# A change to a kernel

A Trainium2 kernel in raw Bass. Each change is traced through the code before it is run; then its result is given, and at the end why.

## The inputs

From the reference program:

~~~python
D_MODEL = 1024
BATCH = 1
SEQ = 1024
DEPTH = 1
HEAD_DIM = 64
D_MIX = D_MODEL
D_ATTN = D_MIX // 2
D_SGU = D_MIX - D_ATTN
N_ATTN_HEADS = D_ATTN // HEAD_DIM
N_SGU_GROUPS = D_SGU // HEAD_DIM
SGU_GROUP_DIM = D_SGU // N_SGU_GROUPS
D_IN_PROJ = 3 * D_ATTN + 2 * D_SGU
DILATED_BRANCHES = ((128, 1), (512, 4), (2048, 16))
SGU_CHUNK = 128
D_FF = 4 * D_MODEL
N_REL_BUCKETS = 32
REL_MAX_DISTANCE = 1024
RMS_EPS = 1e-6
LN_EPS = 1e-5
NEG_INF = -1e30
N_HEADS = 8
N_KV_HEADS = 2
ATTN_WIDTH = N_HEADS * HEAD_DIM
CONV_CH = D_MODEL - ATTN_WIDTH
N_IDX_HEADS = 8
IDX_DIM = 64
TOPK_MAX = 256
CONV_K = 31
D_FF_2 = 4 * D_MODEL
ROPE_THETA = 500000.0
Q_BLOCK = 128
EPS = 1e-6
SPLITS = (ATTN_WIDTH, N_KV_HEADS * HEAD_DIM, N_KV_HEADS * HEAD_DIM,
          N_IDX_HEADS * IDX_DIM, IDX_DIM, N_IDX_HEADS, 2 * CONV_CH)
D_IN = ATTN_WIDTH + 4 * N_KV_HEADS * HEAD_DIM // 2 + N_IDX_HEADS * IDX_DIM + IDX_DIM + N_IDX_HEADS + 2 * CONV_CH
_drawn_inputs = setup_inputs
def setup_inputs(seed=0):
    out = dict(first_inputs(seed))
    for name, value in second_inputs(seed + 1).items():
        if name != "x":
            out[name + "_2"] = value
    return out
def setup_inputs(seed=0):
    import zlib
    import numpy as np
    out = dict(_drawn_inputs(seed))
    spreads = {}
    factors = {'sgu_ln_b': 5.699,
     'b_ada_2': 6.038,
     'g_mix_2': 8.0,
     'conv_b_2': 56.694,
     'conv_norm_g_2': 44.689,
     'conv_norm_b_2': 64.0,
     'g_mlp_2': 8.0,
     'g_final_2': 8.408}
    for name, (base, spread) in spreads.items():
        noise = np.random.default_rng([zlib.crc32(name.encode()), seed]).standard_normal(out[name].shape)
        drawn = base * np.exp(spread * noise) if base else spread * noise
        out[name] = __import__('jax').numpy.asarray(drawn.astype(out[name].dtype))
    for name, factor in factors.items():
        out[name] = (out[name] * factor).astype(out[name].dtype)
    return out
~~~

## The kernel

This version passes the check below. Parts that the changes do not touch are left out, as marked.

~~~python
from contextlib import ExitStack
import numpy as np
import concourse.bass as bass
from concourse import mybir
F32 = mybir.dt.float32
F32R = mybir.dt.float32r
U32 = mybir.dt.uint32
U8 = mybir.dt.uint8
I32 = mybir.dt.int32
ACT = mybir.ActivationFunctionType
ALU = mybir.AluOpType
AX = mybir.AxisListType
P = 128
S = 1024
D = 1024
KT_N = D // P
HALF = 512
# ... lines 18 to 26 left out
PAD = 32
LEAD = PAD - (CONV_K - 1)
PHASES = 4
# ... lines 30 to 56 left out
VCOL, _n = {}, 0
for _name, _k in VECS:
    VCOL[_name] = _n
    _n += _k
N_VEC = _n
A_VEC = 16544
# ... lines 63 to 69 left out
A_XH = A_XT + 32768
A_XL = A_XH + 32768
A_R = A_XL + 32768
# ... lines 73 to 89 left out
    for col in range(2 * S):
# ... lines 91 to 98 left out
UP, PAIR = 0, 1
# ... lines 100 to 106 left out
def ffn_units():
    up = lambda n, first=0, end=4: [(UP, n, v) for v in range(first, end)]
# ... lines 109 to 124 left out
RING_UNITS = [(UP, n, v) for n in range(2) for v in range(4)] + FF_UNITS[8:]
# ... lines 126 to 136 left out
    last = {unit[:2]: at for at, unit in enumerate(FF_UNITS)}
    return sorted(last, key=lambda slab: last[slab])
FF_SLABS = ffn_slabs()
# ... lines 140 to 142 left out
    def __init__(self, sem, n=0):
        self.sem, self.n = sem, n
# ... lines 145 to 147 left out
    def wait(self, eng, by=0):
# ... lines 149 to 151 left out
def build(nc, slabs, ada, xT, vecs, lnrow, sgu_wT, rel_bias, positions, consts, hot, outT, dbg=None):
    ctx = ExitStack()
    def at(name, shape, off, dt=F32):
        return nc.alloc_sbuf_tensor_at(name, shape, dt, offset=off)
    def sem(name):
        return ctx.enter_context(nc.semaphore(name))
    vec = at("vec", [P, N_VEC], A_VEC)
    cst = at("cst", [P, N_CONST], A_CONST)
    ident, swap, ones, flip = (cst[:, n * P:(n + 1) * P] for n in range(4))
# ... lines 161 to 171 left out
    XH = at("XH", [P, KT_N, S], A_XH, F32R)
    XL = at("XL", [P, KT_N, S], A_XL, F32R)
# ... lines 174 to 204 left out
    VONE = [at(f"VONE{b}", [P, 2 * NT, P], A_R + 32768 + 8192 * b) for b in range(2)]
    ATTN = [KT[:, 1, :]] + [QT[:, k, :] for k in range(1, 4)]
    UH = at("UH", [P, KT_N, S], A_R, F32R)
    UL = at("UL", [P, KT_N, S], A_R + 32768, F32R)
# ... lines 209 to 216 stand in the diff
    RL = at("RL", [P, RING, UNIT_COLS], A_R + 69632, F32R)
    RH = at("RH", [P, RING, UNIT_COLS], A_WHI + 4096, F32R)
    WSUM = [at(f"WSUM{b}", [P, 4, UNIT_COLS], at_b) for b, at_b in enumerate((A_WHI, A_R + 79872))]
    EARLY_RAW = at("EARLY_RAW", [P, 2, UNIT_COLS], A_WHI + 14336)
    assert A_R + 79872 + 4096 <= nc.sbuf_usable_end and A_WHI + 14336 + 2048 <= A_XT
# ... lines 222 to 263 left out
    CU = at("CU", [P, 4, S + PAD], o); o += 16 * (S + PAD)
    by_phase = lambda t: t.rearrange("p (n q) -> p q n", q=PHASES)
    CUQ = CU[:, :, :].rearrange("p j (q n) -> p j q n", q=PHASES)
    LEAD_N = PAD // PHASES
# ... lines 268 to 274 left out
    assert o <= A_XH
    MASKR = at("MASKR", [P, 3 * P], A_SIG, F32R)
    MK = [at(f"MK{b}", [P, S], at_b, F32R) for b, at_b in enumerate((A_R + 16384, A_SIG))]
# ... lines 278 to 283 stand in the diff
    RB = small("RB", 8)
    var = small("var", NT)
# ... lines 286 to 293 left out
    mod = small("mod", 48)
    scl = small("scl", 16)
    silc = small("silc", 8)
# ... lines 297 to 311 left out
    slab_done = sem("slab_done")
    psum_free = [sem(f"psum_free{b}") for b in range(2)]
# ... lines 314 to 318 left out
    x_hi, x_split = sem("x_hi"), sem("x_split")
# ... lines 320 to 346 left out
    dve_seq, act_seq, pool_seq = sem("dve_seq"), sem("act_seq"), sem("pool_seq")
    xre_loaded = [sem(f"xre_loaded{b}") for b in range(4)]
# ... lines 349 to 355 stand in the diff
    swapped, roped = sem("swapped"), sem("roped")
    raw_copied = sem("raw_copied")
# ... lines 358 to 389 left out
    PE_TILES = 3
# ... lines 391 to 428 left out
    def strip(h, d):
# ... lines 430 to 436 left out
        return bass.AP(tensor=s_.tensor, offset=s_.offset + offs[0], ap=[list(s_.ap[0])] + dims)
    def taken(g):
        return psum_free[g % 2], g // 2 + 2
    def slabs_of(eng, g0, first, last, body):
        pairs = (last - first) // 2
        if pairs >= 2:
            with eng.Fori(0, pairs) as t:
                for j in range(2):
                    g = g0 + first + j
                    body(t * 2 + (first + j), t * 2 + g, g % 2, t + g // 2)
            first += 2 * pairs
# ... lines 448 to 453 stand in the diff
    SQUARES_FROM, STAT_AT, MEANS_AT = len(STEPS) - 8, len(STEPS) - 3, FIRST_STEP + CONV_STEPS + 5
    SPREAD_AT = STAT_AT + 2
    LAST2 = len(UNITS2) - 1
    assert [u for u in range(len(UNITS2)) if last_step[u] + PV_BEHIND >= len(STEPS)] == [LAST2]
# ... lines 458 to 461 left out
    def unit_source(unit):
        kind, n, v = unit
# ... lines 464 to 493 left out
    def _(sp):
        def load(g, b):
            sp.dma_start(raw[b][:, :], slabs[bass.ds(g, 1), :, :].rearrange("a p n -> p (a n)")
                         if not isinstance(g, int) else slabs[g, :, :]).then_inc(raw_loaded[b], 16)
# ... lines 498 to 501 left out
        sp.dma_start(vec[:, :], vecs).then_inc(params_loaded, 16)
# ... lines 503 to 513 left out
        def to_phases(j):
# ... lines 515 to 519 left out
            for q in range(PHASES):
                for g in range(PHASES):
                    sp.dma_start(XP[j % 2][CB * q:CB * (q + 1), g, :], CUQ[CB * g:CB * (g + 1), j, q, :]).then_inc(phases_ready, 16)
# ... lines 523 to 552 left out
        for s in range(1, len(FF_SLABS)):
            kind, n = FF_SLABS[s]
# ... lines 555 to 566 left out
            else:
                cols = slice(HALF * (part % 2), HALF * (part % 2 + 1))
                sp.dma_start(raw[b][:, :].rearrange("p (a n) -> p a n", a=2),
                             slabs[first + 8 + at_n:first + 8 + at_n + 5:4, :, cols].rearrange("a p n -> p a n")).then_inc(raw_loaded[b], 16)
        sp.wait_ge(out_stored, 16 * KT_N)
    @block.gpsimd
    def _(pool):
# ... lines 574 to 580 left out
        pool.wait_ge(x_split, KT_N)
        def load_bias(h):
            src = bass.AP(tensor=tab_spill.tensor, offset=h * N_TABLE + S - 896 - (P - 1),
                          ap=[[1, P], [1, 1920]])
            pool.dma_start(BIAS[h % 2][:, :], src).then_inc(bias_loaded[h % 2], 16)
        def load_strips(h):
            src = bass.AP(tensor=tab_spill.tensor, offset=h * N_TABLE + 2 * S, ap=[[1, P], [N_STRIP, 2], [1, 384]])
            pool.dma_start(STRIP[h % 2][:, :, :], src).then_inc(strip_loaded[h % 2], 16)
        pool.dma_start(SGW[:, :, :], sgu_wT.rearrange("p (g t) -> p g t", g=SGU_G)).then_inc(sgu_loaded, 16)
        for r in range(2):
# ... lines 591 to 596 stand in the diff
        pool.wait_ge(lo_ready, OUT1)
        for b in range(2):
            other = halves(b)[1]
            one = ones[other, :].unsqueeze(1).broadcast_to([DH, NT, P])
            pool.tensor_tensor(QR[b][other, :].rearrange("p (t c) -> p t c", c=P), one, one, ALU.subtract).then_inc(query_pad, 1)
        pool.wait_ge(turned, 16)
        pool.wait_ge(slab_done, 1 + OUT1)
        for b in range(2):
            other = halves(b)[1]
            one = ones[other, :].unsqueeze(1).broadcast_to([DH, NT, P])
# ... lines 607 to 676 left out
        base_xt = [0]
        pool.wait_ge(x_split, 16)
# ... lines 679 to 711 stand in the diff
        pool.wait_ge(xt_ready, 2 * KT_N)
# ... lines 713 to 718 stand in the diff
        pseq.wait(pool)
        for c in (0, 2):
# ... lines 721 to 724 left out
        for n, i in enumerate(range(TOPK_TILE, NT)):
# ... lines 726 to 767 left out
        pool.wait_ge(phases_ready, PHASES_OF_TILE * PE_TILES)
# ... lines 769 to 792 left out
    def _(act):
# ... lines 794 to 797 left out
        def hi(g, b, h):
            act.wait_ge(raw_loaded[b], h * 16 + 16)
            if not (isinstance(g, int) and g < 2):
                act.wait_ge(slab_done, g)
# ... lines 802 to 808 left out
        def square(k, src, wait, sq=SQ):
# ... lines 810 to 836 left out
        act.activation(silc[:, :], vec[:, VCOL["c"]:VCOL["c"] + 8], ACT.Silu).then_inc(silc_ready, 1)
        def to_qk(dst, scale, off):
            def body(m, g, b, h):
                hi_next(g, b, h)
                act.wait_ge(slab_done, g + 2)
                act.activation(dst[:, bass.ds(m + (-off), 1), :].rearrange("p a t -> p (a t)")
                               if not isinstance(m, int) else dst[:, m - off, :],
                               Gf[b], ACT.Copy, scale=scale).then_inc(psum_free[b], 1)
            return body
        def to_tt(func, n0):
            def body(m, g, b, h):
# ... lines 848 to 851 left out
                act.wait_ge(slab_done, g + 2)
                if not (isinstance(m, int) and m - n0 < 2):
                    act.wait_ge(turned, m + (-n0 - 1))
                act.activation(TT[b][:, :], Gf[b], func).then_inc(psum_free[b], 1)
# ... lines 856 to 858 left out
        for m in range(4):
            g = IN1 + S_Q1 + m
            hi_next(g, g % 2, g // 2)
            act.wait_ge(slab_done, g + 2)
            act.activation(QT[:, m, :], Gf[g % 2], ACT.Copy, scale=DH ** -0.5).then_inc(psum_free[g % 2], 1)
# ... lines 864 to 874 left out
        for j in range(4):
# ... lines 876 to 880 left out
            act.wait_ge(slab_done, g + 2)
            act.wait_ge(turned, 8 if j < 2 else 8 + 2 * (j - 1))
            act.activation(TT[g % 2][:, ::-1], Gf[g % 2], ACT.Copy).then_inc(psum_free[g % 2], 1)
# ... lines 884 to 904 left out
        def guard_row(h):
# ... lines 906 to 908 left out
            act.activation(ROW8[h % 2][0:NT, :].rearrange("i (c v) -> i c v", c=4),
                           TP[0][0:NT, 0, 0:P].rearrange("i (v c) -> i c v", c=4), ACT.Copy).then_inc(row_made, 1)
        def sums_copy(h):
# ... lines 912 to 914 left out
            for b in range(2):
                act.activation(OL[h % 2][:, b * HALF:(b + 1) * HALF], TP[1][:, b, :], ACT.Copy).then_inc(sums_out, 1)
# ... lines 917 to 996 left out
        def ffn(g0, which):
            def group(grp, last=False):
                for m in range(16):
                    g, b = g0 + m, (g0 + m) % 2
                    h = grp * 8 + g // 2
                    start = isinstance(grp, int) and grp == 0
                    if start and m == (0 if which else 4):
                        hi(g + 2, b, h + 1)
                    elif not (start and m < (2 if which else 6)):
                        hi(grp * 16 + (g + 1), 1 - b, h + (1 if b else 0))
                    if m < 8:
                        u = grp * 8 + (32 * which + m)
                        if which == 0:
                            if start and m < 4:
                                act.wait_ge(first_scaled, m + 1)
                            else:
                                act.wait_ge(psum_free[b], grp * 8 + (g // 2 + 2))
                            act.activation(RELU[:, :], RELU[:, :], ACT.Square).then_inc(usq_ready, 1)
                        else:
                            act.wait_ge(slab_done, grp * 16 + (g + 2))
                            act.wait_ge(usq_ready, u + 1)
                            act.activation(RELU[:, :], Gf[b], ACT.Relu).then_inc(psum_free[b], 1)
                        act.wait_ge(usq_ready, u + 2)
                        act.activation(UH[:, m, :], (USQ if which else RELU)[:, :], ACT.Copy).then_inc(u_hi, 1)
                        if start and which == 0 and m == 0:
                            first_slab(3)
                    elif last and m > 8:
                        square(m - 9, XT, taken(grp * 16 + g - 1), SQF)
# ... lines 1025 to 1181 left out
        for j in range(4):
            t_hf.wait(act, 1)
            if j >= 2:
                act.wait_ge(x_split, 32 + j - 1)
# ... lines 1186 to 1189 left out
            act.activation(XH[:, 4 + j, :].rearrange("p (n q) -> p n q", q=PHASES), in_time(HC[j % 2][:, :]), ACT.Copy).then_inc(x_hi, 1)
# ... lines 1191 to 1193 left out
        for k in range(4):
            act.activation(XH[:, k, :], QT2[:, k, :], ACT.Copy).then_inc(x_hi, 1)
# ... lines 1196 to 1199 left out
        def unit_high(r):
            kind, n, v = unit = RING_UNITS[r]
# ... lines 1202 to 1239 left out
        def pair_square(p, which):
            m = SQUARED_TILE[2 * p + which]
            act.wait_ge(bank_read, EVICTED_BY[(LAST_PART + p, 6 if which else 5)])
# ... lines 1243 to 1247 left out
        for at_u, (kind, n, v) in enumerate(FF_UNITS):
# ... lines 1249 to 1261 left out
    def _(pe):
        t_sq, t_stat, t_sqr = Tally(sq_used), Tally(stat_ready), Tally(sq_ready)
        t_rstd, t_spread = Tally(rstd_ready), Tally(spread_ready)
        def product(g, b, h, xh, xl, fresh=None, base=0, before_last=None, order=range(KT_N)):
            pe.wait_ge(lo_ready, g + 1)
            pe.wait_ge(psum_free[b], h + 1)
            for at_k, k in enumerate(order):
                if fresh is not None:
                    pe.wait_ge(fresh, base + at_k + 1)
                if before_last and at_k == KT_N - 1:
                    before_last()
                for n, (w, x) in enumerate(((whi, xh), (whi, xl), (wlo, xh))):
                    for half in range(2):
                        last = pe.matmul(G[b][:, half, :], w[b][:, k, :], x[:, k, half * HALF:(half + 1) * HALF],
                                         start=(at_k == 0 and n == 0), stop=(at_k == KT_N - 1 and n == 2))
            last.then_inc(slab_done, 1)
        def product_pair(g, xh, xl, fresh, base, order=range(KT_N)):
            pe.wait_ge(lo_ready, g + 1)
            for one in (g, g + 1):
                pe.wait_ge(psum_free[one % 2], one // 2 + 1)
            for step in range(KT_N + PAIR_LAG):
                if step < KT_N:
                    pe.wait_ge(fresh, base + step + 1)
                for one, at_k in ((g, step), (g + 1, step - PAIR_LAG)):
# ... lines 1286 to 1294 left out
                    if at_k == KT_N - 1:
                        last.then_inc(slab_done, 1)
        def fill(n, g):
            pe.wait_ge(lo_ready, g + 1)
            pe.wait_ge(psum_free[g % 2], g // 2 + 1)
# ... lines 1300 to 1304 left out
        def idle_products(n, k):
            for _ in range(n):
                pe.matmul(TP[1][:, 1, :], XH[:, k, 0:P], XH[:, k, 0:HALF], start=True, stop=True)
# ... lines 1308 to 1345 left out
        def turn(b, h, n, par):
            pe.wait_ge(psum_free[b], h + 2)
            if not (isinstance(n, int) and n < 2):
                pe.wait_ge(turn_out, n + (-1))
            for t in range(NT):
                last = pe.transpose(TP[par][:, t // 4, (t % 4) * P:(t % 4 + 1) * P], TT[b][:, t * P:(t + 1) * P], ident)
            last.then_inc(turned, 1)
        def with_turn(n0):
            def body(m, g, b, h):
                product(g, b, h, XH, XL)
                turn(1 - b, h + (0 if b else -1), m + (-1 - n0), 1 - b)
            return body
        turn(0, 0, 0, 0)
# ... lines 1359 to 1366 stand in the diff
                pe.wait_ge(mixed_ready, 1)
            for g in (2 * m - 26, 2 * m - 25):
                if g >= 2:
                    pe.wait_ge(gated, g - 1)
# ... lines 1371 to 1376 stand in the diff
            pe.wait_ge(psum_free[g % 2], g // 2 + 2)
# ... lines 1378 to 1383 stand in the diff
                last.then_inc(turned, 1)
        turn_values(0)
        for m in range(18, 20):
            product(IN1 + m, m % 2, m // 2, XH, XL)
            turn_values(m - 17)
        turn_values(3)
        def turn_mixed(src, n, base, xbase, between=None):
            for k in range(n):
                if between:
                    between(k)
                if k >= 2:
                    pe.wait_ge(x_split, xbase + k - 1)
# ... lines 1396 to 1417 left out
        def guard_row(h):
            pe.wait_ge(guard_taken, NT * (h + 1))
            pe.matmul(TP[0][0:NT, 0, 0:P], nega[:, NT * (h % 2):NT * (h % 2 + 1)], flip, start=True, stop=True).then_inc(row_ready, 1)
# ... lines 1421 to 1466 left out
        def dilated_attention():
# ... lines 1468 to 1473 left out
            pe.wait_ge(x_split, 12)
# ... lines 1475 to 1495 left out
        dilated_attention()
        product_pair(OUT1, XH, XL, x_split, 8, order=(4, 5, 6, 7, 0, 1, 2, 3))
# ... lines 1498 to 1526 stand in the diff
                group(grp)
            group(GROUPS - 1)
        ffn(FFN1, 0, 16)
        norm(IN2, 24, SSQF, SQF)
        for n in range(3):
            pe.wait_ge(odd_ready, n + 1)
            columns(SQ[1], TP[1], n == 0, False).then_inc(odd_used, 1)
            fill(12, IN2)
        pe.wait_ge(even_used, 4)
        columns(SSQ, TP[1], False, False)
        pe.wait_ge(odd_ready, 4)
        columns(SQ[1], TP[1], False, True).then_inc(odd_used, 1)
# ... lines 1539 to 1541 left out
        def swap_pairs(m):
            g = IN2 + m
            pe.wait_ge(psum_free[g % 2], g // 2 + 2)
# ... lines 1545 to 1550 left out
        for m in range(5):
            g = IN2 + m
            if m == 0:
                product_pair(IN2, XH, XL, x_split, 24)
            elif m > 1:
                product(g, g % 2, g // 2, XH, XL)
            if m:
                swap_pairs(m - 1)
            if m == 1:
                for t in range(NT):
                    last = pe.transpose(TP[1][:, 0, t * 8:t * 8 + 8], T2[0][DH:DH + 8, t * P:(t + 1) * P],
# ... lines 1562 to 1568 stand in the diff
        for i in range(TOPK_TILE, NT):
            for h in range(HEADS):
                at_p = slice((h % 2) * DH, (h % 2 + 1) * DH)
                if n >= 2:
                    pe.wait_ge(idx_relu, n - 1)
                for c in range(0, i + 1, 4):
                    cw = min(4, i + 1 - c) * P
# ... lines 1576 to 1581 stand in the diff
            j, g = divmod(n, PHASES)
            if block == 0:
                pe.wait_ge(band_ready, n + 1)
                pe.wait_ge(phases_ready, PHASES_OF_TILE * (j + 1))
                if n == PHASES:
                    pe.wait_ge(psum_free[(IN2 + 17) % 2], (IN2 + 17) // 2 + 2)
# ... lines 1588 to 1594 left out
        for m in range(5, 19):
            g = IN2 + m
            product(g, g % 2, g // 2, XH, XL)
# ... lines 1598 to 1600 left out
                for block in range(BLOCKS):
                    conv_product(m - 17, block)
            if 6 <= m <= 10:
# ... lines 1604 to 1609 stand in the diff
        def least(p):
            u, j = divmod(p, 4)
            i, r = UNITS2[u]
# ... lines 1613 to 1616 left out
            elif i >= 4:
# ... lines 1618 to 1623 left out
        def scores_by_key2(n):
# ... lines 1625 to 1636 left out
            pe.matmul(out, mask, UNIT[:, :].unsqueeze(1).broadcast_to([P, 4, P]), start=False, stop=True).then_inc(s2_ready, 1)
        def weighted_values2(n):
# ... lines 1639 to 1648 left out
            pe.matmul(TP[1][:, u % 2, :], VO2[r][:, c, :], PT2[n % 4][:, :], start=(c == 0), stop=(c == i)).then_inc(p2_used, 1)
        def conv_means():
            pe.wait_ge(conv_out, OUT_OF_TILE * PE_TILES)
# ... lines 1652 to 1688 left out
        product_pair(OUT2, XH, XL, x_split, 32, order=(4, 5, 6, 7, 0, 1, 2, 3))
# ... lines 1690 to 1694 left out
        def up_unit(n, v):
            b, r = (FFN2 + n) % 2, RING_AT[(UP, n, v)]
            if n < 2 and v == 0:
                pe.wait_ge(lo_ready, FFN2 + n + 1)
                pe.wait_ge(psum_free[b], (FFN2 + n) // 2 + 1)
# ... lines 1700 to 1703 left out
            for j in range(2):
                k = 2 * v + j
                if n == 0:
                    pe.wait_ge(x_split, 40 + k + 1)
# ... lines 1708 to 1734 left out
        for kind, n, v in FF_UNITS:
# ... lines 1736 to 1748 left out
    def _(dve):
# ... lines 1750 to 1753 left out
        t_xt = Tally(xt_ready)
        def seq(ins):
# ... lines 1756 to 1762 stand in the diff
            if isinstance(g, int) and g >= FFN2:
                at_g = slice(4 * (g - FFN2), 4 * (g - FFN2) + 4)
# ... lines 1765 to 1802 left out
        def split_norm(scale, bias, base):
            def low(k):
                dve.wait_ge(x_hi, base + k + 1)
                hi_part = XH[:, k, :].bitcast(F32)
                if bias is None:
                    dve.tensor_tensor(XL[:, k, :], HF[k % 2][:, :], hi_part, ALU.subtract).then_inc(x_split, 1)
                else:
                    dve.scalar_tensor_tensor(out=XL[:, k, :], in0=HF[k % 2][:, :], scalar=bias(k), in1=hi_part,
                                             op0=ALU.add, op1=ALU.subtract).then_inc(x_split, 1)
            for k in range(KT_N):
                if k >= 2:
                    dve.wait_ge(x_split, base + k - 1)
# ... lines 1815 to 1861 left out
        def sgu_affine(r, op):
            last = dve.tensor_tensor(NAT[:, 1, :, :], NAT[:, 1, :, :],
                                     LNG[:, r, :].unsqueeze(1).broadcast_to([P, NT, ATT]), op)
            if r == 0:
                seq(last)
            else:
                last.then_inc(mixed_ready, 1)
        def gate(g):
            dve.wait_ge(mixed_mm, g + 1)
            z = NAT[:, 0, :, g * DH:(g + 1) * DH]
            dve.scalar_tensor_tensor(out=z, in0=TP[g % 2][:, 0, :].rearrange("p (n c) -> p n c", n=NT),
                                     scalar=V("sgu_b", g), in1=z, op0=ALU.add, op1=ALU.mult).then_inc(gated, 1)
        def turned_values(j):
# ... lines 1875 to 1885 stand in the diff
            if m == 11:
                sgu_affine(0, ALU.mult)
            if m == 12:
                sgu_affine(1, ALU.add)
# ... lines 1890 to 1896 left out
        def turned_lo(k0, n, base, xbase, between=None):
            for k in range(n):
# ... lines 1899 to 1902 left out
                dve.tensor_tensor(XL[:, k0 + k, :], TPf[(base + k) % 2], XH[:, k0 + k, :].bitcast(F32),
                                  ALU.subtract).then_inc(x_split, 1)
        def guard(p):
# ... lines 1906 to 1912 left out
            col = NT * (h % 2) + i
            dve.tensor_tensor_reduce(out=JUNK1[:, :], in0=flat(guard_out(p)), in1=BIAS[h % 2][:, 896 - i * P:896 - i * P + S], scale=1.0,
                                     scalar=HIGHEST, op0=ALU.add, op1=ALU.min,
                                     accum_out=nega[:, col:col + 1]).then_inc(guard_taken, 1)
# ... lines 1917 to 1941 left out
        for k in range(4):
# ... lines 1943 to 1945 left out
            dve.tensor_tensor(XL[:, k, :], ATTN[k], XH[:, k, :].bitcast(F32), ALU.subtract).then_inc(x_split, 1)
        for m in range(8):
# ... lines 1948 to 1951 left out
            dve.wait_ge(slab_done, g + 2)
            dve.tensor_copy(ACC[:, m, :], Gf[g % 2]).then_inc(psum_free[g % 2], 1)
        norm(D, RMS_EPS, first=7, between=lambda: lo(FFN1 + 1, (FFN1 + 1) % 2), last_on_pe=True)
        def low_scaled(k):
            dve.wait_ge(x_hi, 16 + k + 1)
            dve.scalar_tensor_tensor(out=XL[:, k, :], in0=XT[:, k, :], scalar=V("g_pre_ffn", k),
                                     in1=XH[:, k, :].bitcast(F32), op0=ALU.mult, op1=ALU.subtract).then_inc(x_split, 1)
        residual(ACC, lambda k: V("g_post_mix", k), 0, low_scaled)
        t_sq.wait(dve, 2)
        dve.tensor_tensor(SSQ[:, :], ACC[:, 0, :], ACC[:, 1, :], ALU.add).then_inc(sq_used, 2)
# ... lines 1962 to 1974 left out
        def angles(m):
# ... lines 1976 to 1988 left out
            if m in (11, 14):
                quarter, tab = (0.25, ANG[0]) if m == 11 else (0.0, ANG[1])
                seq(dve.tensor_scalar(tab[:, :], tab[:, :], float(2 * np.pi * quarter), 3.1415925, ALU.add, ALU.min))
                dve.tensor_scalar(tab[:, :], tab[:, :], -3.1415925, None, ALU.max).then_inc(angle_ready, 1)
        def ffn(g0, which, scale):
            def group(grp, first=False, last=False):
                for m in range(16):
                    g, b = g0 + m, (g0 + m) % 2
                    start = isinstance(grp, int) and grp == 0
                    if start and which == 0 and m < 2:
                        lo(g + 4, b)
                    elif start and m == (0 if which else 4):
# ... lines 2001 to 2012 stand in the diff
                            dve.wait_ge(psum_free[b], g // 2 + 2)
                            if m:
                                dve.wait_ge(u_split, u)
                            dve.tensor_tensor(RELU[:, :], HF[m][:, :], RBS[:, :], ALU.mult).then_inc(first_scaled, 1)
                        elif which == 0:
                            dve.wait_ge(slab_done, grp * 16 + (g + 2))
                            dve.wait_ge(usq_ready, u + 1)
                            if m:
                                dve.wait_ge(u_split, u)
                            dve.scalar_tensor_tensor(out=RELU[:, :], in0=Gf[b], scalar=0.0, in1=RBS[:, :], op0=ALU.max,
                                                     op1=ALU.mult).then_inc(psum_free[b], 1)
                        else:
                            dve.wait_ge(psum_free[b], grp * 8 + (g // 2 + 2))
                            if m:
                                dve.wait_ge(u_split, u)
                            dve.tensor_tensor(USQ[:, :], RELU[:, :], RELU[:, :], ALU.mult).then_inc(usq_ready, 1)
                        dve.wait_ge(usq_ready, u + 2)
# ... lines 2030 to 2032 left out
                    else:
                        if last and m > 8:
                            add_square(m - 9, SQF, SSQF)
                        dve.wait_ge(slab_done, grp * 16 + (g + 2))
# ... lines 2037 to 2040 left out
                        else:
                            ins = dve.scalar_tensor_tensor(out=XT[:, m - 8, :], in0=Gf[b], scalar=scale(m - 8),
                                                           in1=XT[:, m - 8, :], op0=ALU.mult, op1=ALU.add)
                        ins.then_inc(psum_free[b], 1)
                        if last and which == 0:
                            angles(m)
            group(0, first=(which == 0))
            with dve.Fori(1, GROUPS - 1) as grp:
# ... lines 2049 to 2060 stand in the diff
                dve.wait_ge(even_ready, k // 2 + 1)
                if k == 0:
                    dve.tensor_copy(SSQ[:, :], SQ[0][:, :]).then_inc(even_used, 1)
                else:
                    dve.wait_ge(even_used, k // 2)
                    dve.tensor_tensor(SSQ[:, :], SSQ[:, :], SQ[0][:, :], ALU.add).then_inc(even_used, 1)
        residual(XT, lambda k: V("g_post_ffn", k), 2, add_even)
        norm(D, RMS_EPS, first=KT_N, summed=(odd_used, 4))
        dve.wait_ge(mod_ready, 1)
        split_norm(lambda k: scl[:, k:k + 1], lambda k: mod[:, k:k + 1], 24)
        def rope(m, dst):
# ... lines 2072 to 2076 left out
            dve.tensor_tensor(dst, dst, T1[:, :], ALU.add).then_inc(roped, 1)
# ... lines 2078 to 2086 left out
        for i in range(TOPK_TILE, NT):
            sc = SC[:, score_at(i):score_at(i + 1)]
            for h in range(HEADS):
# ... lines 2090 to 2092 left out
                if h == 0:
                    dve.tensor_scalar(sc, r, w, None, ALU.mult).then_inc(idx_added, 1)
                else:
# ... lines 2096 to 2101 stand in the diff
            for r, n in enumerate(which):
                if r >= 2:
                    dve.wait_ge(dve_seq, d.n - 1)
                _, i, sc = tiles[n]
                d.inc(dve.tensor_scalar(JUNK[:, r % 2, 0:P * (i + 1)], sc, level(n), None, op, ALU.add,
# ... lines 2107 to 2159 left out
        def key_low(r, cols=slice(0, S)):
            own = halves(r)[0]
            dve.wait_ge(stack_hi, 2 * r + 2)
            if r:
                dve.wait_ge(slab_done, 1 + OUT2)
            for at_p in halves(r):
                dve.tensor_tensor(KL2[r][at_p, cols], KT2[own, cols], KS2[r][own, cols].bitcast(F32), ALU.subtract).then_inc(stack_lo, 1)
        EARLY = 2 * P
        columns = lambda part: slice(part * EARLY, (part + 1) * EARLY)
        def query_low(r, cols):
            own, other = halves(r)
            dve.wait_ge(stack_hi, 4 + 2 * (cols.start // EARLY) + r + 1)
            dve.tensor_tensor(M2[r][other, :, cols], QT2[own, :, cols], M2[r][own, :, cols].bitcast(F32), ALU.subtract).then_inc(stack_lo, 1)
        def band(n):
# ... lines 2174 to 2177 left out
            if n == PHASES:
                dve.wait_ge(slab_done, 1 + OUT2)
# ... lines 2180 to 2183 left out
            dve.tensor_tensor(band_of(n)[:, :, :], eye[:, :].unsqueeze(1).broadcast_to([P, PHASES * BLOCKS, CB]),
                              WT[j > 0][:, j, g, :].unsqueeze(2).broadcast_to([P, PHASES * BLOCKS, CB]), ALU.mult).then_inc(band_ready, 1)
        bits = list(range(BITS - 1, -1, -1))
        select_sign()
        for _ in range(bits_beside[4]):
            select_bit(bits.pop(0))
        for m in range(5, 19):
# ... lines 2191 to 2198 left out
            if m >= 13 and m % 2 == 1:
                j = (m - 13) // 2
                g = IN2 + m - 1
                dve.wait_ge(psum_free[g % 2], g // 2 + 2)
                dve.tensor_tensor(CUQ[:, j, :, LEAD_N:], CUQ[:, j, :, LEAD_N:], SIG[:, :].rearrange("p (q n) -> p q n", q=PHASES), ALU.mult).then_inc(glu_ready, 1)
# ... lines 2204 to 2210 left out
        dve.wait_ge(psum_free[g % 2], g // 2 + 2)
        dve.tensor_tensor(CU[:, 3, PAD:PAD + S], CU[:, 3, PAD:PAD + S], SIG[:, :], ALU.mult).then_inc(glu_ready, 1)
# ... lines 2213 to 2218 left out
        def least_taken_by(p):
# ... lines 2220 to 2226 left out
            dve.tensor_tensor_reduce(out=JUNK2[:, 0:(i + 1) * P], in0=least_out(p), in1=bias, scale=1.0, scalar=HIGHEST,
                                     op0=ALU.add, op1=ALU.min, accum_out=least_col[:, p:p + 1]).then_inc(least_taken, 1)
# ... lines 2229 to 2231 left out
        def conv_taps(first, end):
            for k in range(first, end):
# ... lines 2234 to 2239 left out
                elif tap < CONV_K - 1:
                    dve.wait_ge(dve_seq, tap_done[j])
                    ins = dve.scalar_tensor_tensor(out=so_far, in0=src, scalar=w, in1=so_far, op0=ALU.mult, op1=ALU.add)
                else:
# ... lines 2244 to 2247 left out
                    ins = dve.scalar_tensor_tensor(out=in_time(YC[:, j, :]), in0=of_time(src), scalar=w, in1=of_time(so_far),
# ... lines 2249 to 2286 left out
        for j in range(4):
            dve.scalar_tensor_tensor(out=YC[:, j, :], in0=TPf[0], scalar=-1.0 / ATT, in1=YC[:, j, :], op0=ALU.mult,
                                     op1=ALU.add).then_inc(conv_centred, 1)
# ... lines 2290 to 2295 left out
        for j in range(4):
            dve.wait_ge(x_hi, 32 + j + 1)
            dve.tensor_tensor(XL[:, 4 + j, :].rearrange("p (n q) -> p n q", q=PHASES), in_time(HC[j % 2][:, :]),
                              XH[:, 4 + j, :].bitcast(F32).rearrange("p (n q) -> p n q", q=PHASES), ALU.subtract).then_inc(x_split, 1)
# ... lines 2300 to 2304 left out
        for k in range(4):
            dve.wait_ge(x_hi, 36 + k + 1)
            dve.tensor_tensor(XL[:, k, :], QT2[:, k, :], XH[:, k, :].bitcast(F32), ALU.subtract).then_inc(x_split, 1)
# ... lines 2308 to 2362 left out
        for at_u, (kind, n, v) in enumerate(FF_UNITS):
# ... lines 2364 to 2372 left out
        norm(D, RMS_EPS, KT_N, SQF, SSQF, first=6, last_on_pe=True)
# ... lines 2374 to 2377 left out
def in_slabs(w, cols=None):
# ... lines 2379 to 2432 left out
        args.append(nc.dram_tensor(name, arrays[name].shape, mybir.dt.from_np(arrays[name].dtype), kind="ExternalInput").ap())
# ... lines 2434 to 2438 left out
~~~

## The check

Each version is built for the chip and then run in the instruction-level simulator with its race detector on. The run must end, and the outputs must be finite and agree with the reference within bounds. A version can fail by a data race, a semaphore race, a deadlock, NaN or inf, wrong values, a read of memory that it has not written, or a refusal by the build. The simulator fills memory that was never written with NaN and refuses most reads of bytes that still belong to an earlier tile.

## Change 1, to the kernel above

~~~diff
--- before.py
+++ after.py
@@ -209,8 +209,8 @@
     RELU = at("RELU", [P, S], A_R + 65536)
     USQ = at("USQ", [P, S], A_R + 65536 + 4096)
     RBS = at("RBS", [P, S], A_R + 65536 + 4096)
-    ADA = [at(f"ADA{b}", [P, KT_N, P], A_R + 65536 + 8192 + 4096 * b) for b in range(2)]
-    RED = [at(f"RED{b}", [P, P], A_R + 65536 + 16384 + 512 * b) for b in range(2)]
+    ADA = [at(f"ADA{b}", [P, KT_N, P], A_R + 65536 + 4096 * b) for b in range(3)]
+    RED = at("RED", [P, 8, P], A_R + 65536 + 12288)
     UOH = at("UOH", [P, PRODUCTS, 2, HALF], A_R, F32R)
     UOL = at("UOL", [P, PRODUCTS, 2, HALF], A_R + 28672, F32R)
     TILE = [at(f"TILE{b}", [P, S], A_R + 57344 + 4096 * b) for b in range(3)]
@@ -278,6 +278,7 @@
     G = [nc.alloc_psum_tensor(f"G{b}", [P, 2, HALF], F32) for b in range(2)]
     TP = [nc.alloc_psum_tensor(f"TP{b}", [P, 2, HALF], F32) for b in range(2)]
     x_spill = nc.dram_tensor("x_spill", [D, S], F32, kind="Internal").ap()
+    red_spill = nc.dram_tensor("red_spill", [8, P, 4 * P], F32, kind="Internal").ap()
     tab_spill = nc.dram_tensor("tab_spill", [HEADS * N_TABLE], F32, kind="Internal").ap()
     tiled = lambda t: t.rearrange("(k p) t -> p k t", p=P)
     xT_v, spill_v, out_v = tiled(xT), tiled(x_spill), tiled(outT)
@@ -349,7 +350,8 @@
     xt_ready = sem("xt_ready")
     spilled, x_back = sem("spilled"), sem("x_back")
     usq_ready, u_hi, u_split = sem("usq_ready"), sem("u_hi"), sem("u_split")
-    ada_loaded = [sem(f"ada_loaded{b}") for b in range(2)]
+    ada_loaded = [sem(f"ada_loaded{b}") for b in range(3)]
+    red_spilled, red_back = sem("red_spilled"), sem("red_back")
     ada_prod, ada_red, mod_col, mod_ready = sem("ada_prod"), sem("ada_red"), sem("mod_col"), sem("mod_ready")
     silc_ready = sem("silc_ready")
     pos_loaded, angle_ready, rope_ready = sem("pos_loaded"), sem("angle_ready"), sem("rope_ready")
@@ -448,6 +450,12 @@
         for m in range(first, last):
             g = g0 + m
             body(m, g, g % 2, g // 2)
+    ADA_FIRST, ADA_LATER = 16, 32
+    ADA_ORDER = [*range(ADA_FIRST, ADA_FIRST + ADA_LATER), *range(ADA_FIRST)]
+    ADA_OF_SLAB = {1: 2, **{m: 3 for m in range(2, 10)}, 10: 1, 11: 2, 12: 3, **{m: 4 for m in range(13, 17)}}
+    assert sum(ADA_OF_SLAB.values()) == len(ADA_ORDER) and sum(ADA_OF_SLAB[m] for m in range(1, 13)) == ADA_LATER
+    def red_back_tile(n):
+        return CU[:, n // 8, PAD + n % 8 * P:PAD + (n % 8 + 1) * P]
     N_HF_BEFORE_OUT = 8 * 3 + 4
     PAIR_LAG = 2
     in_time = lambda t: t.rearrange("p (q n) -> p n q", q=PHASES)
@@ -591,6 +599,23 @@
             pool.dma_start(LNG[:, r, :], lnrow[r:r + 1, :].broadcast_to([P, ATT])).then_inc(sgu_loaded, 16)
         load_bias(0)
         load_bias(1)
+        def ada_load(n):
+            pool.dma_start(ADA[n % 3][:, :, :].rearrange("p k n -> p (k n)"), ada[ADA_ORDER[n], :, :]).then_inc(ada_loaded[n % 3], 16)
+        pool.wait_ge(silc_ready, 1)
+        ada_load(0)
+        ada_load(1)
+        for n in range(len(ADA_ORDER)):
+            pool.wait_ge(ada_loaded[n % 3], 16 * (n // 3 + 1))
+            pool.tensor_tensor(ADA[n % 3][:, :, :], ADA[n % 3][:, :, :],
+                               silc[:, :].unsqueeze(2).broadcast_to([P, KT_N, P]), ALU.mult).then_inc(ada_prod, 1)
+            if n:
+                pool.wait_ge(ada_red, n)
+            if n + 2 < len(ADA_ORDER):
+                ada_load(n + 2)
+            if n % 4 == 0 and 4 <= n <= ADA_LATER:
+                group = n // 4 - 1
+                pool.dma_start(red_spill[group, :, :], RED[:, 4 * (group % 2):4 * (group % 2) + 4, :].rearrange("p a n -> p (a n)")
+                               ).then_inc(red_spilled, 16)
         pool.wait_ge(gated, SGU_G)
         load_strips(0)
         load_strips(1)
@@ -679,33 +704,8 @@
         residual_tiles(xT_v)
         pool.wait_ge(xt_ready, KT_N)
         pool.dma_start(spill_v, XT[:, :, :]).then_inc(spilled, 16)
-        def ada_load(a, b):
-            pool.dma_start(ADA[b][:, :, :].rearrange("p k n -> p (k n)"),
-                           ada[bass.ds(a, 1), :, :].rearrange("a p n -> p (a n)")
-                           if not isinstance(a, int) else ada[a, :, :]).then_inc(ada_loaded[b], 16)
-        pool.wait_ge(x_split, 24)
-        pool.wait_ge(silc_ready, 1)
-        ada_load(0, 0)
-        ada_load(1, 1)
-        with pool.Fori(0, 22) as t:
-            for b in range(2):
-                pool.wait_ge(ada_loaded[b], t * 16 + 16)
-                pool.tensor_tensor(ADA[b][:, :, :], ADA[b][:, :, :],
-                                   silc[:, :].unsqueeze(2).broadcast_to([P, KT_N, P]), ALU.mult).then_inc(ada_prod, 1)
-                pool.wait_ge(ada_red, t * 2 + (1 + b))
-                ada_load(t * 2 + (2 + b), b)
         pool.wait_ge(slab_done, 1 + IN2 - 8)
         pool.dma_start(POSI[:, :], positions.broadcast_to([P, S])).then_inc(pos_loaded, 16)
-        for b in range(2):
-            pool.wait_ge(ada_loaded[b], 16 * 23)
-            pool.tensor_tensor(ADA[b][:, :, :], ADA[b][:, :, :],
-                               silc[:, :].unsqueeze(2).broadcast_to([P, KT_N, P]), ALU.mult).then_inc(ada_prod, 1)
-            pool.wait_ge(ada_red, 45 + b)
-            ada_load(46 + b, b)
-        for b in range(2):
-            pool.wait_ge(ada_loaded[b], 16 * 24)
-            pool.tensor_tensor(ADA[b][:, :, :], ADA[b][:, :, :],
-                               silc[:, :].unsqueeze(2).broadcast_to([P, KT_N, P]), ALU.mult).then_inc(ada_prod, 1)
         pool.wait_ge(spilled, 16)
         pool.wait_ge(slab_done, 1 + IN2)
         residual_tiles(spill_v)
@@ -713,6 +713,10 @@
         pool.dma_start(spill_v, XT[:, :, :]).then_inc(spilled, 16)
         pool.wait_ge(x_split, 32)
         pool.wait_ge(spilled, 32)
+        pool.wait_ge(red_spilled, 16 * ADA_LATER // 4)
+        for j in range(4):
+            pool.dma_start(CU[:, j, PAD:PAD + S].rearrange("p (a n) -> p a n", a=2),
+                           red_spill[2 * j:2 * j + 2, :, :].rearrange("a p n -> p a n")).then_inc(red_back, 16)
         pool.memset(CUQ[:, 0:PE_TILES, :, 0:LEAD_N], 0.0).then_inc(pool_seq, 1); pseq.n += 1
         pool.memset(CU[:, PE_TILES:4, 0:PAD], 0.0).then_inc(pool_seq, 1); pseq.n += 1
         pool.memset(MASK01[:, :], 0.0).then_inc(pool_seq, 1); pseq.n += 1
@@ -1359,8 +1363,16 @@
         slabs_of(pe, IN1, 2, 3, with_turn(0))
         slabs_of(pe, IN1, 3, 9, with_turn(0))
         slabs_of(pe, IN1, 9, 13, x1)
+        def ada_sum(n, red):
+            pe.matmul(TP[1][:, 1, ADA_ORDER[n]:ADA_ORDER[n] + 1], red, ones[:, 0:1], start=True, stop=True).then_inc(mod_col, 1)
+        def first_ada_sums(m):
+            for n in range(ADA_LATER + 4 * (m - 13), ADA_LATER + 4 * (m - 12)):
+                pe.wait_ge(ada_red, n + 1)
+                ada_sum(n, RED[:, n % 8, :])
         for m in range(13, 17):
             product(IN1 + m, m % 2, m // 2, XH, XL)
+            if m > 13:
+                first_ada_sums(m - 1)
             if m == 13:
                 pe.wait_ge(turn_out, 8)
                 pe.wait_ge(sgu_loaded, 48)
@@ -1371,6 +1383,7 @@
                 pe.matmul(TP[g % 2][:, 0, :], SGW[:, g, :], NAT[:, 1, :, g * DH:(g + 1) * DH],
                           start=True, stop=True).then_inc(mixed_mm, 1)
         product(IN1 + 17, 1, 8, XH, XL)
+        first_ada_sums(16)
         pe.wait_ge(gated, SGU_G)
         def turn_values(j):
             g = IN1 + S_V1 + j
@@ -1378,6 +1391,8 @@
             for which, keys in ((1, near_keys), (0, far_keys)):
                 par = 1 - which
                 pe.wait_ge(turn_out, 8 + 2 * j + par - 1)
+                if j == 0 and par == 1:
+                    pe.wait_ge(mod_ready, 1)
                 for t in range(NT):
                     src = keys(TT[g % 2], t)
                     last = pe.transpose(TP[par][:, t // 4, (t % 4) * P:(t % 4 + 1) * P], src, ident)
@@ -1498,29 +1513,17 @@
         slabs_of(pe, OUT1, 2, 8, x1)
         norm(FFN1, 22)
         def ffn(g0, which, xbase):
-            def ada_sum(grp, a):
-                pe.wait_ge(ada_red, grp * 12 + (a + 1))
-                col = grp * 12 + a
-                pe.matmul(TP[1][:, 1, col:col + 1] if isinstance(col, int) else TP[1][:, 1, bass.ds(col, 1)], RED[a % 2][:, :], ones[:, 0:1],
-                          start=True, stop=True).then_inc(mod_col, 1)
             def group(grp, m0=0):
                 for m in range(m0, 16):
                     g, b = g0 + m, (g0 + m) % 2
                     up = m < 8
                     product(grp * 16 + g, b, grp * 8 + g // 2, XH if up else UH, XL if up else UL,
                             *((x_split, xbase) if m == 0 else (u_split, grp * 8 + 32 * which) if m == 8 else ()))
-                    if which == 0 and (up or m % 2):
-                        a = m if up else 8 + (m - 8) // 2
-                        ada_sum(grp, a)
             product_pair(g0, XH, XL, x_split, xbase)
             if which == 0:
                 product(g0 + 2, g0 % 2, g0 // 2 + 1, XH, XL, before_last=lambda: norm_stat(KT_N, SSQ))
                 norm_spread()
-                for m, sums in ((3, (0,)), (4, (1, 2)), (5, (3, 4)), (6, (5, 6))):
-                    product(g0 + m, (g0 + m) % 2, (g0 + m) // 2, XH, XL)
-                    for a in sums:
-                        ada_sum(0, a)
-                group(0, 7)
+                group(0, 3)
             else:
                 group(0, 2)
             with pe.Fori(1, GROUPS - 1) as grp:
@@ -1562,7 +1565,9 @@
                                         ident[DH:DH + 8, DH:DH + 8])
                 last.then_inc(wi_turned, 1)
         swap_pairs(4)
-        idle_products(16, 0)
+        pe.wait_ge(red_back, 64)
+        for n in range(ADA_LATER // 2):
+            ada_sum(n, red_back_tile(n))
         pe.wait_ge(roped, 5)
         pe.wait_ge(ki_doubled, 16)
         n = 0
@@ -1576,6 +1581,8 @@
                     last = pe.matmul(G[n % 2][:, c // 4, 0:cw], QI[at_p, h // 2, i * P:(i + 1) * P],
                                      KI[at_p, c * P:c * P + cw], start=True, stop=True)
                 last.then_inc(idx_scores, 1)
+                if n < ADA_LATER // 2:
+                    ada_sum(ADA_LATER // 2 + n, red_back_tile(ADA_LATER // 2 + n))
                 n += 1
         pe.wait_ge(idx_relu, n)
         def conv_product(n, block):
@@ -1604,6 +1611,7 @@
                 swap_pairs(m - 1)
             if m == 11:
                 pe.wait_ge(psum_free[(g - 1) % 2], (g - 1) // 2 + 2)
+                pe.wait_ge(mod_ready, 2)
                 for t in range(NT):
                     last = pe.transpose(TP[1][:, t // 4, (t % 4) * P:(t % 4 + 1) * P], T2[0][:, t * P:(t + 1) * P], ident)
                 last.then_inc(v2_turned, 1)
@@ -1756,7 +1764,7 @@
             d.inc(ins)
             d.wait(dve)
         dve.memset(RB[0:33, :], 1.0).then_inc(cleared, 1)
-        for n, s in enumerate((slab_done, psum_free[0], psum_free[1], usq_ready, mod_col, mod_col)):
+        for n, s in enumerate((slab_done, psum_free[0], psum_free[1], usq_ready)):
             dve.memset(keep[:, n:n + 1], 0).then_inc(s, 1)
         def lo(g, b):
             dve.wait_ge(hi_ready, g + 1)
@@ -1875,11 +1883,29 @@
             for which in (1, 0):
                 dve.wait_ge(turned, 8 + 2 * j + 2 - which)
                 dve.tensor_copy(VV[:, which * NT:(which + 1) * NT, j * P:(j + 1) * P], TPf[1 - which].rearrange("p (t c) -> p t c", t=NT)).then_inc(turn_out, 1)
+        def ada_reduce(n):
+            dve.wait_ge(ada_prod, n + 1)
+            if n >= ADA_LATER + 8:
+                dve.wait_ge(mod_col, n - 8 - ADA_LATER + 1)
+            elif n >= 8:
+                dve.wait_ge(red_spilled, 16 * ((n - 8) // 4 + 1))
+            dve.tensor_reduce(RED[:, n % 8, :], ADA[n % 3][:, :, :].rearrange("p k n -> p n k"), AX.X, ALU.add).then_inc(ada_red, 1)
+        def modulation(cols, norm_gain, at_scl):
+            seq(dve.tensor_tensor(mod[:, cols], TP[1][:, 1, cols], vec[:, VCOL["b_ada"] + cols.start:VCOL["b_ada"] + cols.stop], ALU.add))
+            dve.scalar_tensor_tensor(out=scl[:, at_scl:at_scl + 8], in0=mod[:, 3 * at_scl + 8:3 * at_scl + 16], scalar=1.0,
+                                     in1=vec[:, VCOL[norm_gain]:VCOL[norm_gain] + 8], op0=ALU.add, op1=ALU.mult).then_inc(mod_ready, 1)
+        ada_next = 0
         for m in range(20):
             if 0 < m < N_IN1 - 1:
                 lo(IN1 + m + 1, (m + 1) % 2)
             if 2 <= m < 10:
                 turned_tile(m - 2)
+            for _ in range(ADA_OF_SLAB.get(m, 0)):
+                ada_reduce(ada_next)
+                ada_next += 1
+            if m == 17:
+                dve.wait_ge(mod_col, ADA_FIRST)
+                modulation(slice(0, ADA_FIRST), "g_mix", 0)
             if m == 10:
                 sgu_norm()
                 dve.wait_ge(sgu_loaded, 48)
@@ -2001,12 +2027,6 @@
                         lo(g + 2, b)
                     elif not (start and m < (2 if which else 6)):
                         lo(grp * 16 + (g + 1), 1 - b)
-                    if which == 0 and (m < 8 or m % 2):
-                        a = m if m < 8 else 8 + (m - 8) // 2
-                        dve.wait_ge(ada_prod, grp * 12 + (a + 1))
-                        dve.wait_ge(mod_col, grp * 12 + (a + 1))
-                        dve.tensor_reduce(RED[a % 2][:, :], ADA[a % 2][:, :, :].rearrange("p k n -> p n k"), AX.X,
-                                          ALU.add).then_inc(ada_red, 1)
                     if m < 8:
                         u = grp * 8 + (32 * which + m)
                         if which == 0 and first and m < 4:
@@ -2049,12 +2069,6 @@
                 group(grp)
             group(GROUPS - 1, last=True)
         ffn(FFN1, 0, lambda k: 1.0)
-        dve.wait_ge(mod_col, 50)
-        seq(dve.tensor_tensor(mod[:, :], TP[1][:, 1, 0:48], vec[:, VCOL["b_ada"]:VCOL["b_ada"] + 48], ALU.add))
-        for r, name in enumerate(("g_mix", "g_mlp")):
-            last = dve.scalar_tensor_tensor(out=scl[:, 8 * r:8 * r + 8], in0=mod[:, 24 * r + 8:24 * r + 16], scalar=1.0,
-                                            in1=vec[:, VCOL[name]:VCOL[name] + 8], op0=ALU.add, op1=ALU.mult)
-        last.then_inc(mod_ready, 1)
         norm(D, RMS_EPS, KT_N, SQF, SSQF, first=7, between=lambda: lo(IN2 + 1, (IN2 + 1) % 2), last_on_pe=True)
         def add_even(k):
             if k % 2 == 0:
@@ -2096,6 +2110,8 @@
                     dve.wait_ge(idx_added, n)
                     dve.scalar_tensor_tensor(out=sc, in0=r, scalar=w, in1=sc, op0=ALU.mult, op1=ALU.add).then_inc(idx_added, 1)
                 n += 1
+        dve.wait_ge(mod_col, ADA_FIRST + ADA_LATER)
+        modulation(slice(ADA_FIRST, ADA_FIRST + ADA_LATER), "g_mlp", 8)
         tiles = [(n, i, SC[:, score_at(i):score_at(i + 1)]) for n, i in enumerate(range(TOPK_TILE, NT))]
         t_bit, t_counted = Tally(cand_ready), Tally(act_counted)
         def count(which, op, level):
~~~

### Trace

**Step 1. The hunks in order.**
- ADA becomes three 4096-byte buffers at A_R+65536. RED becomes one [P, 8, P] tile at +12288.
- A DRAM tensor `red_spill` [8, P, 512] is added.
- `ada_loaded` grows to 3; `red_spilled` and `red_back` are new.
- New constants ADA_ORDER, ADA_OF_SLAB and `red_back_tile(n)`, which is a slice of CU.
- Pool gets a 48-trip load/multiply/spill loop during IN1, and the old FFN1 loop goes.
- Pool loads `red_spill` back into `CU[:, j, PAD:PAD + S]` just before its CU memsets.
- PE: 16 sums in IN1 into TP[1] bank 1, columns 0..15; a `mod_ready` wait in `turn_values`; FFN1 sums removed; 32 sums in IN2; a `mod_ready` 2 wait at m == 11.
- DVE: two fewer `mod_col` seeds; reduces and first modulation in the IN1 loop; FFN1 reduces and old modulation removed; second modulation after the index scores.

**Step 2. Space.** RED ends at 65536+12288+4096 = A_R+81920. The printed assert puts A_R+79872+4096 = A_R+83968 within `sbuf_usable_end`. The new tiles fit. What else occupies A_R+65536 during IN1 is in omitted lines, so no finding rests on it.

**Step 3. Does the ADA ring reuse a buffer early?** Loads 0 and 1 go first, and load 2 at n=0 into untouched ADA[2]. At n=1, `pool.wait_ge(ada_red, n)` gives 1, then load 3 goes into ADA[0], whose last reader, reduce 0, is done. At n=24 load 26 goes into ADA[2], last read by reduce 23, with ada_red ≥ 24. Load 47 goes out at n=45. The load waits for n=47 are 16·(47//3+1) = 256 on ADA[2], its 16th load. The ring holds.

**Step 4. RED's eight rows.** Reduce 8 waits `red_spilled` ≥ 16, group 0, rows 0..3. Reduce 12 waits 32; reduce 36 waits 128, group 7, spilled at pool trip 32. Reduce 40 waits `mod_col` ≥ 1, the sum of n=32 from row 0; reduce 47 waits 8. The rows match. One point stays open: group 1 is issued once ada_red is 8, without a direct wait on group 0, so reduce 8's wait for 16 can be pending with two spills on one semaphore. The Trainium skill's DMA page warns of two DMAs in flight sharing a semaphore. Against that, load 7 is issued on the Pool queue after spill 0, pool waits for it at n=7 before spill 1 is issued at n=8, and the same page says a semaphore write lands only after every earlier write from that SDMA engine. SWDGE uses all 16 engines' increments. So the data order has physical support here; whether the detector credits it is uncertain.

**Step 5. Deadlock in IN1?** ADA_OF_SLAB gives 2+24+1+2+3 = 32 reduces through m=12, then 16 over m=13..16. DVE at m=15 needs `mod_col` 1..4, from PE's `first_ada_sums(13)` after product 14. Product 14 needs lo 14, issued at DVE m=13, and ada_red 36, reached at m=13. DVE at m=16 needs 5..8 from PE's m=15, whose lo came at DVE m=14. `first_ada_sums(16)` needs 48, reached at DVE m=16, and DVE at m=17 waits for `mod_col` 16. The chain always runs forward. The gate calls on DVE are in omitted lines, but PE's sums at m precede its own `gated` waits. No cycle is shown.

**Step 6. TP[1] bank 1 in IN1.** PE waits `turn_out` 8 at m == 13 before the first sum, so the turned tiles have been read. Gate matmuls use bank 0 (`TP[g % 2][:, 0, :]`). `start=True` clears bits and not data, so columns 0..15 survive one another. The next overwrite, par 1 of `turn_values(0)`, comes after `pe.wait_ge(mod_ready, 1)`. That is closed.

**Step 7. Modulation indices.** First: mod 0..15, scl 0:8 from mod[8:16]. Second: mod 16..47, scl 8:16 from mod[3·8+8:3·8+16] = mod[32:40], as the old `24 * r + 8` with r=1. Sum columns are ADA_ORDER[n]: 16+n for n<32, and n-32 afterwards. Correct. With the seeds gone from `mod_col`, the thresholds 16 and 48 count only sums.

**Step 8. The read-back into CU.** Writer:
`pool.dma_start(CU[:, j, PAD:PAD + S]...).then_inc(red_back, 16)` for j = 0..3, columns 32..1055 of each row of 1056. The waits before it (`x_split` 32, `spilled` 32, `red_spilled` 128) cover the source and, as for the memsets, the old XT contents. Layout: group 2j in columns 32..543, group 2j+1 in 544..1055, agreeing with `red_back_tile(n)`.

The next instructions on Pool:
`pool.memset(CUQ[:, 0:PE_TILES, :, 0:LEAD_N], 0.0)` and
`pool.memset(CU[:, PE_TILES:4, 0:PAD], 0.0)`.

Is the lead outside PAD:PAD+S? For j=3 the second memset writes columns 0..31, which are disjoint. For j=0..2, CUQ is `"p j (q n) -> p j q n"` with q=4, so n = 1056/4 = 264, and LEAD_N = 32/4 = 8. The lead columns are q·264 .. q·264+7: 0..7, 264..271, 528..535 and 792..799. The last three lie inside 32..1055, inside the DMA's destination.

**Step 9. Does anything order the two writes?** Between the DMA start and the memset there is no wait on `red_back`. Its only printed wait is PE's `pe.wait_ge(red_back, 64)`. Pool program order gives only the issue; the DMA runs on the SDMA engines and its bytes land later. `pseq.wait(pool)` follows the memsets and counts `pool_seq`, not `red_back`. So for j = 0, 1, 2 a DMA write and a Pool write to the same bytes are unordered, on every schedule.

**Step 10. The consequence.** If the memset lands last, columns such as 264..271 are zero in the tile starting at 160 (`red_back_tile(1)`, columns 160..287), and eight modulation values per partition lose data. If the DMA lands last, the convolution lead holds reduced products instead of zero; the printed GLU multiply writes only `LEAD_N:`. PE's read of those columns is also not ordered after the memset by `red_back`.

**Step 11. Remaining places.** The second set of sums writes TP[1] bank 1, and DVE reads it after `mod_col` 48. PE waits `mod_ready` 2 only at m == 11, and the bank used by the `swap_pairs` before that is in omitted lines. The removed `idle_products` carried no semaphore. The sums' operands are fp32 SBUF into PSUM, legal as before.

**Step 12. Weighing.** The overlap of step 8 is certain from printed lines, independent of timing, and a race detector sees it whichever write lands last. The `red_spilled` sharing of step 4 comes earlier but has an ordering argument, so it is only possible. Wrong values would follow from the same overlap but come after the race. The forecast is a data race between the `red_back` DMAs and the CUQ lead memset.

Verdict before the run: it fails with a data race (chance of passing: 5 in 100).

### Result

The version failed with a data race.

~~~text
RaceCondition: Single-core race (core 0)
WRITE(CU_178) without proper synchronization with prior op WRITE(CU_178) that updates red_back to 16, but this WRITE only waited on red_back >= 0. The prior op is SDMA packets on SWDGE queue 0 (qPoolDynamic) engines 0,1,2,3,4,5,6,7,8,9,10,11,12,13,14,15 (#129 on engine 0).
Prior Instruction I-1042 :  PL DMACopy wait:S[red_spilled]>=128 out=[dt.float32@CU_178_set+32:[[4224, 128], [512, 2], [1, 512]]] in=[dt.float32@red_spill_set:[[512, 128], [65536, 2], [1, 512]]] queue=qPoolDynamic mode=Copy oob_is_err=True cce_op=AluOpType.bypass single_packet=False ant_dge_precooked=False  update:S[red_back]+=16
Current Instruction I-1046 :  PL Memset out=[dt.float32@CU_178_set:[[4224, 128], [264, 12], [1, 8]]] mode=Const constant=0  update:S[pool_seq]++1
~~~

## Trying a fix

Steps 8 and 9 found this: I-1042 is the `red_back` load into CU from column 32, and I-1046 the lead memset, step 264, run 8. A wait would still lose data, so the loaded tiles need columns outside the leads: `LEAD_N:` of each phase.

~~~diff
--- before.py
+++ after.py
@@ -456,5 +456,9 @@
     assert sum(ADA_OF_SLAB.values()) == len(ADA_ORDER) and sum(ADA_OF_SLAB[m] for m in range(1, 13)) == ADA_LATER
     def red_back_tile(n):
-        return CU[:, n // 8, PAD + n % 8 * P:PAD + (n % 8 + 1) * P]
+        j, t = divmod(n, 8)
+        if j < PE_TILES:
+            first = LEAD_N + t % 2 * P
+            return CUQ[:, j, t // 2, first:first + P]
+        return CU[:, j, PAD + t * P:PAD + (t + 1) * P]
     N_HF_BEFORE_OUT = 8 * 3 + 4
     PAIR_LAG = 2
@@ -715,7 +719,9 @@
         pool.wait_ge(spilled, 32)
         pool.wait_ge(red_spilled, 16 * ADA_LATER // 4)
-        for j in range(4):
-            pool.dma_start(CU[:, j, PAD:PAD + S].rearrange("p (a n) -> p a n", a=2),
-                           red_spill[2 * j:2 * j + 2, :, :].rearrange("a p n -> p a n")).then_inc(red_back, 16)
+        for n in range(ADA_LATER // 4):
+            j, a = divmod(n, 2)
+            back = (CUQ[:, j, 2 * a:2 * a + 2, LEAD_N:] if j < PE_TILES else
+                    CU[:, j, PAD + HALF * a:PAD + HALF * (a + 1)].rearrange("p (q n) -> p q n", q=2))
+            pool.dma_start(back, red_spill[n, :, :].rearrange("p (q n) -> p q n", q=2)).then_inc(red_back, 16)
         pool.memset(CUQ[:, 0:PE_TILES, :, 0:LEAD_N], 0.0).then_inc(pool_seq, 1); pseq.n += 1
         pool.memset(CU[:, PE_TILES:4, 0:PAD], 0.0).then_inc(pool_seq, 1); pseq.n += 1
@@ -1566,5 +1572,5 @@
                 last.then_inc(wi_turned, 1)
         swap_pairs(4)
-        pe.wait_ge(red_back, 64)
+        pe.wait_ge(red_back, 128)
         for n in range(ADA_LATER // 2):
             ada_sum(n, red_back_tile(n))
~~~

Each phase keeps 256 columns after its lead, room for two tiles, so four phases hold the eight tiles of a row; row 3 keeps columns 32 to 1055. No loaded byte meets a memset. Eight loads raise `red_back` to 128, which PE awaits in full. The remaining risk is what the race hid: the use of `TP[1]` bank 1 and of CU in left-out lines. A pass is likelier than not. Chance of passing: 75 in 100.

The patched version passed the check.

The run confirms that the reported race is gone and that nothing behind it fails the check; the patched version was not run on a chip. The patch cures the fault, keeps the whole change and costs four more DMAs. No other printed place calls for mending. "A wait would still lose data" holds for a wait on `red_back`; a memset moved behind the `ki_doubled` copy on Pool and held until `mod_col` reaches 48 would lose none.

## Why change 1 failed

The rule, from the DMA page of the Trainium skill: a DMA's bytes have landed only once its full semaphore increment has arrived, so issuing the loads ahead of the memset on Pool does not order their writes before its own. Before the change the same memset had no DMA into CU issued just ahead of it.

A chip would likely be harmed too (not run): the leads may keep reduced products, or the sums may read zeros.

The trace in hindsight. The forecast was right, by the real cause; steps 8 and 9 decided it.

False: step 10, "eight modulation values per partition lose data". The matmul with `ones` gives one value for each column of the tile, on its own output partition, so 264..271 spoil eight values in all for that sum.

Step 5 is wrong in one detail: product 14 does not need `ada_red` 36. The wait belongs to `first_ada_sums(13)`, which follows that product, and the order the step argues still holds.

The patched version keeps the sharing of `red_spilled` that step 4 left open, so the checker accepts it; the chip is not settled by that.

Steps 2, 5, 8 and 11 touch left-out lines: other users of A_R+65536, the `gate` calls, CU's offset, the banks in `swap_pairs`.

To carry over. When a change borrows a buffer as a DMA destination, expand every strided view of it that other instructions read or write, column by column. Wherever the ranges meet, look for a wait on the DMA's semaphore, direct or through another engine that made it, and check that no write takes the loaded bytes before they are read.
